# A change to a kernel

A Trainium2 kernel in Tile for eight cores. Each change is traced through the code before it is run; then its result is given, and at the end why.

## The inputs

From the reference program:

~~~python
D_MODEL = 1024
BATCH = 1
SEQ = 512
DEPTH = 2
N_A_LAYERS = DEPTH // 2
N_B_LAYERS = DEPTH - N_A_LAYERS
CONV_KERNEL = 31
HEAD_DIM = 64
N_HEADS = D_MODEL // HEAD_DIM
DILATED_GROUPS = ((128, 1), (512, 4), (2048, 16))
N_DGROUPS = len(DILATED_GROUPS)
GROUP_WIDTH = N_HEADS * HEAD_DIM
BLOCK = 128
ROPE_THETA = 10000.0
N_EXPERT_GROUPS = 4
EXPERTS_PER_GROUP = 4
N_EXPERTS = N_EXPERT_GROUPS * EXPERTS_PER_GROUP
TOP_K_INNER = 2
D_EXPERT = D_MODEL // 2
EPS = 1e-6
kernel_name = "yoco_conformer_dilated_attn_hmoe"
_drawn_inputs = setup_float32
def setup_float32(seed: int = 0) -> dict:
    key = jax.random.key(0)
    ks = jax.random.split(key, 24)
    f32 = jnp.float32
    D = D_MODEL
    def nrm(k, shape, fan_in):
        return jax.random.normal(k, shape, f32) * (fan_in ** -0.5)
    def gain(k, shape):
        return 1.0 + 0.05 * jax.random.normal(k, shape, f32)
    def bias(k, shape):
        return 0.02 * jax.random.normal(k, shape, f32)
    return {
        "x": jax.random.normal(ks[0], (BATCH, SEQ, D), f32),
        "a_norm": gain(ks[1], (N_A_LAYERS, D)),
        "a_w_in": nrm(ks[2], (N_A_LAYERS, D, 2 * D), D),
        "a_b_in": bias(ks[3], (N_A_LAYERS, 2 * D)),
        "a_w_dw": nrm(ks[4], (N_A_LAYERS, CONV_KERNEL, D), CONV_KERNEL),
        "a_b_dw": bias(ks[5], (N_A_LAYERS, D)),
        "a_ln_g": gain(ks[6], (N_A_LAYERS, D)),
        "a_ln_b": bias(ks[7], (N_A_LAYERS, D)),
        "a_w_out": nrm(ks[8], (N_A_LAYERS, D, D), D),
        "a_b_out": bias(ks[9], (N_A_LAYERS, D)),
        "kv_norm": gain(ks[10], (D,)),
        "w_kv": nrm(ks[11], (D, 2 * N_DGROUPS * GROUP_WIDTH), D),
        "b_norm": gain(ks[12], (N_B_LAYERS, D)),
        "b_w_q": nrm(ks[13], (N_B_LAYERS, D, N_DGROUPS * GROUP_WIDTH), D),
        "b_w_o": nrm(ks[14], (N_B_LAYERS, GROUP_WIDTH, D), GROUP_WIDTH),
        "ffn_norm": gain(ks[15], (DEPTH, D)),
        "router_group": nrm(ks[16], (DEPTH, D, N_EXPERT_GROUPS), D),
        "router_expert": nrm(ks[17], (DEPTH, N_EXPERT_GROUPS, D, EXPERTS_PER_GROUP), D),
        "w_gate": nrm(ks[18], (DEPTH, N_EXPERTS, D, D_EXPERT), D),
        "w_up": nrm(ks[19], (DEPTH, N_EXPERTS, D, D_EXPERT), D),
        "w_down": nrm(ks[20], (DEPTH, N_EXPERTS, D_EXPERT, D), D_EXPERT),
        "final_norm": gain(ks[21], (D,)),
    }
def setup_float32(seed=0):
    import zlib
    import numpy as np
    out = dict(_drawn_inputs(seed))
    spreads = {}
    factors = {'kv_norm': 3.571, 'b_norm': 8.0}
    for name, (base, spread) in spreads.items():
        noise = np.random.default_rng([zlib.crc32(name.encode()), seed]).standard_normal(out[name].shape)
        drawn = base * np.exp(spread * noise) if base else spread * noise
        out[name] = __import__('jax').numpy.asarray(drawn.astype(out[name].dtype))
    for name, factor in factors.items():
        out[name] = (out[name] * factor).astype(out[name].dtype)
    return out
def setup_inputs():
    return {k: jnp.asarray(v).astype(jnp.bfloat16) for k, v in setup_float32(0).items()}
~~~

## The kernel

This version passes the check below. Parts that the changes do not touch are left out, as marked.

~~~python
import ml_dtypes
import numpy as np
import concourse.bass as bass
from concourse import mybir
from contextlib import ExitStack
F16 = mybir.dt.float16
BF = mybir.dt.bfloat16
F32 = mybir.dt.float32
F32R = mybir.dt.float32r
I32 = mybir.dt.int32
ALU = mybir.AluOpType
AF = mybir.ActivationFunctionType
# ... lines 13 to 16 left out
def input_shard_spec():
    c8 = ("core_a", "core_b", "hbm")
    return {
        "a_w_dw": (None, None, c8),
        "a_b_dw": (None, c8),
# ... lines 22 to 25 left out
CW = {}
def _consts():
# ... lines 28 to 44 left out
        ("l2", (i[:, None] < 64) & (t[:, None] < t[None, :])),
        ("ones2", np.repeat(i[:, None] < 64, 128, axis=1)),
        ("sel", sel.reshape(128, 512)),
        ("blk", np.repeat(i[:, None] // 32 == np.arange(4)[None, :], 2, axis=1)),
        ("none", none), ("diag", diag), ("prev", prev), ("diag2", diag), ("m4", m4),
        ("diagT", diag.T), ("prevT", prev.T), ("m4T", m4.T),
    ]
    off = 0
    for n, a in parts:
        CW[n] = (off, a.shape[1])
        off += a.shape[1]
    big = np.concatenate([np.asarray(a, np.float32) for _, a in parts], 1).astype(ml_dtypes.bfloat16)
    pos = np.arange(512, dtype=np.float32)
    inv = (np.float32(10000.0) ** (-np.arange(0, 64, 2, dtype=np.float32) / np.float32(64))).astype(np.float32)
    ang = (pos[:, None] * inv[None, :]).astype(np.float32)
    cos, sin = np.cos(ang).T, np.sin(ang).T
    cs = np.concatenate([np.concatenate([cos] * 4, 0), np.concatenate([sin, -sin, sin, -sin], 0)], 1)
    return np.eye(128, dtype=np.float32).astype(ml_dtypes.bfloat16), big, cs.astype(np.float32)
def kernel(tc, ins, outs):
# ... lines 64 to 69 stand in the diff
    P = es.enter_context(tc.sbuf_pool(name="pers", bufs=1))
    PS = es.enter_context(tc.psum_pool(name="ps", bufs=7))
    PW = es.enter_context(tc.psum_pool(name="pw", bufs=1))
    pa = tc.sbuf_pool(name="pa", bufs=1, side="right")
    PA = pa
    pa = PA.__enter__()
    def ps(dt=F32, n=512):
        return PS.tile([128, n], dt, tag="ps", name="ps")
    def dump(name, ap, shape, dt=F32):
        if DBG is None:
            return
        d = DBG(name, shape, dt)
        SP.dma_start(out=d[:], in_=ap)
    def after(inst, dep):
        tc.add_manual_dep(inst.ins, dep.ins.name, mybir.DependencyInfo(mybir.DependencyClass.Sync, mybir.DependencyReason.DATA))
        return inst
    def rsqrt_bits(y, t, v):
        V.tensor_scalar(t.bitcast(I32), v.bitcast(I32), 1, None, op0=ALU.logical_shift_right)
        V.tensor_scalar(y.bitcast(I32), t.bitcast(I32), -1.0, float(0x5F3759DF), op0=ALU.mult, op1=ALU.add)
    def newton_col(pool, y, v, tag):
        n = y.shape[1]
        t = pool.tile([128, n], F32, tag=tag + "t", name="nt")
        hv = pool.tile([128, n], F32, tag=tag + "h", name="nh")
        rsqrt_bits(y, t[:], v)
        V.tensor_scalar(hv[:], v, -0.5, None, op0=ALU.mult)
        for _ in range(2):
            if n == 1:
                V.scalar_tensor_tensor(t[:], y, hv[:], y, ALU.mult, ALU.mult)
            else:
                V.tensor_tensor(t[:], y, y, ALU.mult)
                V.tensor_tensor(t[:], t[:], hv[:], ALU.mult)
# ... lines 101 to 121 stand in the diff
    SP.dma_start(out=sn[24:32, :], in_=ins["b_norm"][0].rearrange("(k p) -> k p", p=128))
    wout = P.tile([128, 8, 1024], BF, tag="wo", name="wout")
    wsr = ins["a_w_out"][0].rearrange("(k p) n -> p k n", p=128)
    xo = pa.tile([128, 512], BF, name="xo")
    for h in range(2):
        SP.dma_start(out=xo[64 * h:64 * h + 64, :], in_=ins["x"][0, bass.ds(pid * 64, 64), 512 * h:512 * h + 512])
    def bcast_row(src, name, pool=P):
        t = pool.tile([128, 512], BF, name=name)
        for h in range(2):
            SP.dma_start(out=t[64 * h:64 * h + 64, :], in_=src[:, 512 * h:512 * h + 512].broadcast_to([64, 512]))
        return t
    bo = bcast_row(ins["a_b_out"], "bo", pa)
    rg = P.tile([128, 4, 4, 4], BF, name="rg")
    re = P.tile([128, 2, 4, 2, 4, 4], BF, name="re")
    gj = P.tile([128, 4, 4], BF, name="gj")
    SP.dma_start(out=rg[:].rearrange("p a j g -> p a (j g)"), in_=ins["router_group"].rearrange("l (h p j) g -> p (l h) (j g)", p=128, j=4))
    SP.dma_start(out=gj[:], in_=ins["ffn_norm"].rearrange("l (h p j) -> p (l h) j", p=128, j=4))
    for l in range(2):
        SP.dma_start(out=re[:, l].rearrange("p g h j e -> p (g h) (j e)"), in_=ins["router_expert"][l].rearrange("g (h p j) e -> p (g h) (j e)", p=128, j=4))
    for q in range(4):
        SP.dma_start(out=wout[:, 2 * q:2 * q + 2, :], in_=wsr[:, 2 * q:2 * q + 2, :])
    SP.dma_start(out=cb[:], in_=nc.inline_tensor(cbig, name="k_big")[:])
    gff = [bcast_row(ins["ffn_norm"][l:l + 1, :], f"gff{l}") for l in range(2)]
    gfin = bcast_row(ins["final_norm"].rearrange("(o d) -> o d", o=1), "gfin")
    def alloc_moe(pool, l):
        return (pool.tile([128, 2, 8, 512], BF, name=f"wg{l}"), pool.tile([128, 2, 8, 512], BF, name=f"wu{l}"),
                pool.tile([128, 2, 4, 1024], BF, name=f"wd{l}"))
    def load_moe(w, l, which):
        res = []
        for j in range(2):
            for s in which:
                src = ins[("w_gate", "w_up", "w_down")[s]][l, j].rearrange("(k p) f -> p k f", p=128)
                nk = src.shape[1] // 2
                for q in range(2):
# ... lines 156 to 162 stand in the diff
    V.tensor_copy(onesr[:], onesf[:])
    ones16 = P.tile([128, 128], F16, name="ones16")
    V.memset(ones16[:], 1.0)
    wz = P.tile([128, 512], BF, name="wz")
    V.memset(wz[:], 1.0)
    identf = P.tile([128, 128], F32, name="identf")
    ident16 = P.tile([128, 128], F16, name="ident16")
    V.tensor_copy(identf[:], identb[:])
    G.tensor_copy(ident16[:], identb[:])
    iota = P.tile([128, 192, 16], F16, name="iota")
    def cc_(name):
        o, n = CW[name]
        return cb[:, o:o + n]
    wbank = PW.tile([128, 512], F32, name="wbank")
    def warm(n, dep=None):
        w = wbank
        for _ in range(n):
# ... lines 180 to 212 stand in the diff
    newton_col(pa, rstd4[:], vv[:], "n4")
# ... lines 214 to 219 stand in the diff
    csb = pa.tile([128, 8, 64], F32, name="csb")
    pgq = []
    for hf in range(2):
        cs = slice(256 * hf, 256 * hf + 256)
        pg, pq = ps(), ps()
        for k in range(8):
            T.matmul(pg[:, 0:256], lhsT=wr[:, k, 128:256], rhs=xT[:, k, cs], start=k == 0, stop=k == 7)
# ... lines 227 to 236 stand in the diff
        tg = pa.tile([128, 256], F32, tag="tg", name="tg", bufs=2)
        V.tensor_tensor(tg[:], pg[:, 0:256], rbc[:, cs], ALU.mult)
        th = pa.tile([128, 256], F32, tag="tha", name="tha", bufs=2)
# ... lines 240 to 256 stand in the diff
    V.tensor_scalar(gq[:], snT[:, 24:32], 0.125, None, op0=ALU.mult)
    pairf = P.tile([128, 128], F32, name="pairf")
    G.tensor_copy(pairf[:], cc_("pair"))
    rts = P.tile([128, 2, 2, 4, 20], F32, name="rts")
    for l in range(2):
        gb = gj[:, 2 * l:2 * l + 2, :].unsqueeze(3).broadcast_to([128, 2, 4, 4])
        G.tensor_tensor(rts[:, l, :, :, 0:4], rg[:, 2 * l:2 * l + 2], gb, ALU.mult)
        for g in range(4):
            G.tensor_tensor(rts[:, l, :, :, 4 + 4 * g:8 + 4 * g], re[:, l, g], gb, ALU.mult)
    xb = P.tile([128, 512], F32, name="xb")
    G.tensor_tensor(xb[:], xo[:], bo[:], ALU.add)
    def exchange(pairs, **kw):
        with tc.collective(replica_groups=RG, shared_outs=[d for d, _ in pairs], sems=len(pairs)) as cc:
            for (d, s), sem in zip(pairs, cc.sems):
                cc.remote_dma_broadcast_einops(d, s, remote_sem=sem, **kw)
            for (d, s), sem in zip(pairs, cc.sems):
                cc.wait_inc(sem, 16, acquire=[d])
    A2A = dict(rearrange="R p S f -> S p R f")
    AG = dict(repeat="R p f -> S p R f")
    x1 = P.tile([128, 512], F32, tag="xA", name="x1")
    with tc.sbuf_pool(name="ln", bufs=1) as L:
        cin = L.tile([128, 8, 64], F32, name="cin")
        exchange([(cin[:], csb[:])], **A2A)
        dump("cin", cin[:].rearrange("p a b -> p (a b)"), [128, 512])
        c2 = L.tile([128, 8, 128], F32R, name="c2")
        gate0 = A.activation(c2[:, :, 64:128], cin[:], AF.Square)
        V.tensor_copy(c2[:, :, 0:64], cin[:])
        pm = ps()
# ... lines 285 to 290 stand in the diff
        var = L.tile([128, 64], F32, name="var")
        warm(4, i_mu)
        V.scalar_tensor_tensor(var[:], pm[:, 64:128], 1.0 / 1024, mu2[:], ALU.mult, ALU.subtract)
        i_var = V.tensor_scalar(var[:], var[:], 0.0, 1e-6, op0=ALU.max, op1=ALU.add)
        rs = L.tile([128, 64], F32, name="rs")
        newton_col(L, rs[:], var[:], "n64")
        warm(2, i_var)
        d = L.tile([128, 8, 64], F32, name="d")
        th = L.tile([128, 8, 64], F32, name="thl")
        s = L.tile([128, 8, 64], F32, name="s")
# ... lines 301 to 314 stand in the diff
            V.tensor_tensor(slo[:, qs], s[:, qs], shi[:, qs], ALU.subtract)
            for pi, sx in enumerate((shi, slo)):
                for r in range(4 * q, 4 * q + 4):
                    for h in range(2):
                        T.matmul(px[64 * h:64 * h + 64, :], lhsT=sx[:, r, :], rhs=wout[:, r, 512 * h:512 * h + 512],
                                 start=(pi == 0 and r == 0), stop=(pi == 1 and r == 7))
# ... lines 321 to 337 stand in the diff
        A.activation(jk[:], x[:], AF.Square, accum_out=sq[:])
        pp = ps()
        T.matmul(pp[:, 0:1], lhsT=pairf[:], rhs=sq[:], start=True, stop=True)
        v = pool.tile([128, 1], F32, tag="rv", name="rv")
        V.tensor_scalar(v[:], pp[:, 0:1], 1e-6, None, op0=ALU.add)
# ... lines 343 to 349 stand in the diff
            sq = M.tile([128, 1], F32, name="rsq")
            A.activation(jk[:], x[:], AF.Square, accum_out=sq[:])
            hT2 = M.tile([128, 4, 2, 128], F32, tag="S", name="hT2")
            hv = x[:].rearrange("p (c j) -> p j c", j=4)
            for jj in range(2):
                pt = ps()
                for j in range(2):
                    T.transpose(pt[:, 128 * j:128 * j + 128], hv[:, 2 * jj + j, :], identf[:])
                src = pt[:, 0:256].rearrange("p (j h t) -> p j h t", j=2, h=2)
                for u in range(2):
                    (V.tensor_copy if jj == 0 else A.copy)(hT2[:, 2 * jj:2 * jj + 2, :, 64 * u:64 * u + 64], src)
            pr = ps()
            T.matmul(pr[:, 0:1], lhsT=pairf[:], rhs=sq[:], start=True, stop=True)
            rv = M.tile([128, 1], F32, name="rv")
            V.tensor_scalar(rv[:], pr[:, 0:1], 1e-6, None, op0=ALU.add)
            r = M.tile([128, 1], F32, name="rr")
            newton_col(M, r[:], rv[:], "n1")
            h16 = M.tile([128, 512], F16, name="h16")
            hall = M.tile([128, 8, 512], F16, tag="hall", name="hall")
            V.scalar_tensor_tensor(h16[:], x[:], r[:], gff[l][:], ALU.mult, ALU.mult)
            pl = ps()
# ... lines 371 to 378 left out
            warm(8, i_lg)
            gm = M.tile([128, 1], F32, name="gm")
            V.tensor_reduce(gm[:], lg[:, 0:4], axis=AX.X, op=ALU.max)
# ... lines 382 to 384 left out
            V.tensor_tensor(sel[:], lg[:, 4:20].rearrange("p (g e) -> p g e", g=4), pen[:].unsqueeze(2).broadcast_to([128, 4, 4]), ALU.add)
# ... lines 386 to 389 left out
            V.tensor_scalar(nm1[:], m8[:, 0:1], -1.0, None, op0=ALU.mult)
            ngm = M.tile([128, 1], F32, name="ngm")
            V.tensor_scalar(ngm[:], gm[:], -1.0, None, op0=ALU.mult)
            ee = M.tile([128, 16], F32, name="ee")
            A.activation(ee[:], self2, AF.Exp, bias=nm1[:])
            eg = M.tile([128, 4], F32, name="eg")
            sg = M.tile([128, 1], F32, name="sg")
            A.activation(eg[:], lg[:, 0:4], AF.Exp, bias=ngm[:], accum_out=sg[:])
            gt = M.tile([128, 16], F32, name="gt")
            sw = M.tile([128, 1], F32, name="sw")
            V.scalar_tensor_tensor(gt[:], self2, m8[:, 1:2], ee[:], ALU.is_ge, ALU.mult, accum_out=sw[:])
            den = M.tile([128, 1], F32, name="den")
            V.scalar_tensor_tensor(den[:], sw[:], 2.0, sg[:], ALU.mult, ALU.mult)
            V.reciprocal(den[:], den[:])
            gl = M.tile([128, 16], F32, name="gl")
            i_gl = V.tensor_scalar(gl[:], gt[:], den[:], None, op0=ALU.mult)
            warm(4, i_gl)
            gall = M.tile([128, 8, 16], F32, name="gall")
            exchange([(gall[:], gl[:])], **AG)
# ... lines 409 to 414 stand in the diff
            pp = ps()
# ... lines 416 to 423 stand in the diff
            yp = M.tile([128, 2, 8, 256], F16, name="yp")
            S = M.tile([128, 192, 16], F16, tag="S", name="S")
            def onehot(c0, c1, qq):
                n = c1 - c0
                V.tensor_tensor(S[:, c0:c1, :], iota[:, c0:c1, :], qq[:].unsqueeze(1).broadcast_to([128, n, 16]), ALU.is_equal)
            def body(C, add):
                nb = 1 if C == 128 else 2
                fb = 4 // nb
                hg = M.tile([128, 8, 2, C], F16, tag="hg", name="hg")
                for j4 in range(4):
                    pgs = [ps(), ps()]
                    for rr in range(8):
                        for h in range(2):
                            T.matmul(pgs[h][:, 0:2 * C], lhsT=hall[64 * h:64 * h + 64, rr, 128 * j4:128 * j4 + 128],
                                     rhs=S[64 * h:64 * h + 64, 0:C, 2 * rr:2 * rr + 2].rearrange("p c j -> p j c"), start=rr == 0, stop=rr == 7)
# ... lines 439 to 449 stand in the diff
                    for b in range(nb):
                        pg, pu = ps(), ps()
                        for wt, pd in ((wg, pg), (wu, pu)):
                            for f in range(fb):
# ... lines 454 to 510 stand in the diff
                                             rhs=yy[:, 512 * h + 256 * hc:512 * h + 256 * hc + 256],
                                             start=u == 0 and i_ == 0, stop=u == 1 and i_ == len(terms) - 1)
                        dst = yp[:, hc, rr:rr + 2, :].rearrange("p a b -> p (a b)")
                        if add:
                            V.tensor_tensor(dst, py[:], dst, ALU.add)
                        elif rr % 4 == 0:
# ... lines 517 to 535 stand in the diff
            for hc in range(2):
                for rr in range(8):
                    T.matmul(py[:, 256 * hc:256 * hc + 256], lhsT=ident16[:], rhs=yin[:, hc, rr, :], start=hc == 0 and rr == 0, stop=hc == 1 and rr == 7)
            V.tensor_tensor(xout[:], py[:], x[:], ALU.add)
# ... lines 540 to 547 stand in the diff
    x3 = P.tile([128, 512], F32, tag="xA", name="x3")
    wo = P.tile([128, 8, 1024], BF, tag="wo", name="wo")
    with tc.sbuf_pool(name="att", bufs=1, reuse_waits="tile") as M:
        def msk(name, n, rep):
            o, _ = CW[name]
            return cb[:, o:o + n].unsqueeze(1).broadcast_to([128, rep, n])
        r = rms_scale(M, x2)
        xn = M.tile([128, 512], F16, name="xn")
        V.tensor_scalar(xn[:], x2[:], r[:], None, op0=ALU.mult)
        pt = ps(F16, 512)
        for j in range(4):
            T.transpose(pt[:, 128 * j:128 * j + 128], xn[:, 128 * j:128 * j + 128], ident16[:])
        xnT = M.tile([128, 512], F16, name="xnT")
        V.tensor_copy(xnT[:], pt[:])
        xall = M.tile([128, 8, 512], F16, name="xall")
        exchange([(xall[:], xnT[:])], **AG)
        xa = xall[:].rearrange("p r (j h t) -> p r j h t", j=4, h=2)
        xph = M.tile([128, 8, 4, 128], F16, tag="big8", name="xph")
        xp = xall[:].rearrange("p r (j h i f) -> p j h f r i", j=4, h=2, f=4)
        for k in range(8):
            for p in range(4):
                e = (A.copy if p == 0 and k < 4 else G.tensor_copy)
                ev2 = e(xph[:, k, p, :].rearrange("p (r i) -> p r i", r=8), xp[:, k % 4, k // 4, p])
        wos = ins["b_w_o"][0].rearrange("(k p) n -> p k n", p=128)
        for q in range(4):
            after(SP.dma_start(out=wo[:, 2 * q:2 * q + 2, :], in_=wos[:, 2 * q:2 * q + 2, :]), ev2)
        for i_ in load_moe(mw1, 1, (0, 1, 2)):
            after(i_, ev2)
        qk = M.tile([128, 6, 512], F16, name="qk")
        ab = {}
        def rot(g):
            a, b = ab[g]
            pr = ps()
            T.matmul(pr[:], lhsT=cc_("perm"), rhs=b[:], start=True, stop=True)
            V.tensor_tensor(qk[:, g, :], pr[:], a[:], ALU.add)
        order = [0, 3, 1, 4, 2, 5]
        for n, g in enumerate(order):
            pq = ps()
            for k in range(8):
                T.matmul(pq[:], lhsT=wq[:, k, g, :], rhs=xa[:, :, k % 4, k // 4, :], start=k == 0, stop=k == 7)
            a = M.tile([128, 512], F16, tag="ra", name="ra", bufs=2)
            b = M.tile([128, 512], F16, tag="rb", name="rb", bufs=2)
            V.tensor_tensor(b[:], pq[:], ccst[:, 512:1024], ALU.mult)
            V.tensor_tensor(a[:], pq[:], ccst[:, 0:512], ALU.mult)
# ... lines 592 to 602 left out
        def max0(bp):
            bank = [ps(), ps()]
            for h in range(2):
                if bp == 0:
                    T.matmul(bank[h][:], lhsT=identb[:], rhs=cb[:, CW["none"][0]:CW["none"][0] + 512], start=True, stop=False)
                else:
                    T.matmul(bank[h][:], lhsT=identb[:], rhs=msk("prev", 256, 2), start=True, stop=False)
# ... lines 610 to 616 left out
            for h in range(2):
                V.tensor_reduce(mx0[:, 2 * bp:2 * bp + 2, h], bank[h][:].rearrange("p (u c) -> p u c", u=2), axis=AX.X, op=ALU.max)
        def max12(bp):
            bank = [ps(), ps()]
            for h in range(2):
                T.matmul(bank[h][:], lhsT=identb[:], rhs=msk("diag2", 256, 2), start=True, stop=False)
# ... lines 623 to 628 left out
            for h in range(2):
                V.tensor_reduce(mx12[:, h, 2 * bp:2 * bp + 2], bank[h][:].rearrange("p (u c) -> p u c", u=2), axis=AX.X, op=ALU.max)
        def val0(b):
            pv = ps()
            for k in range(8):
                for u in range(2):
                    T.matmul(pv[64 * u:64 * u + 64, 0:128], lhsT=xa[:, 2 * b + u, k % 4, k // 4, :], rhs=wq[:, k, 6, :], start=k == 0, stop=k == 7)
            A.copy(v0[:, b, :], pv[:, 0:128])
        def val12(p):
            pv = ps()
            for k in range(8):
                T.matmul(pv[:, 0:256], lhsT=xph[:, k, p, :], rhs=wq[:, k, 7:9, :].rearrange("p a b -> p (a b)"), start=k == 0, stop=k == 7)
            A.copy(v12[:, p, :], pv[:, 0:256])
# ... lines 642 to 655 left out
        o_, _ = CW["blk"]
        V.tensor_tensor(mxx[:].rearrange("q b h p -> q b (h p)"), mx12[:].rearrange("q h p -> q (h p)").unsqueeze(1).broadcast_to([128, 4, 8]),
                        cb[:, o_:o_ + 8].rearrange("q (b o) -> q b o", o=2)[:, :, 0:1].broadcast_to([128, 4, 8]), ALU.mult)
        pm = ps()
# ... lines 660 to 667 left out
        for h in range(2):
            V.tensor_tensor(D[:, h, 0:512].rearrange("p (b c) -> p b c", b=4), ident16[:].unsqueeze(1).broadcast_to([128, 4, 128]),
                            nm16[:, h, :].unsqueeze(2).broadcast_to([128, 4, 128]), ALU.mult)
        PT = M.tile([128, 2, 4, 512], F16, tag="big8", name="PT")
        for bi in range(4):
            bank = [ps(), ps()]
            for h in range(2):
                if bi < 2:
# ... lines 676 to 678 left out
                    T.matmul(bank[h][:], lhsT=identb[:], rhs=msk("diagT", 256, 2), start=False, stop=False)
                else:
                    T.matmul(bank[h][:], lhsT=ones16[:], rhs=D[:, h, 0:512].rearrange("p (i f) -> p f i", f=4), start=True, stop=False)
                    T.matmul(bank[h][:], lhsT=identb[:], rhs=msk(("diagT", "m4T")[bi - 2], 128, 4), start=False, stop=False)
            if bi < 2:
# ... lines 684 to 688 left out
                for h in range(2):
                    A.activation(PT[:, h, bi, :], bank[h][:], AF.Exp)
            else:
# ... lines 692 to 694 left out
                for h in range(2):
                    A.activation(PT[:, h, bi, :].rearrange("p (i f) -> p f i", f=4), bank[h][:].rearrange("p (f i) -> p f i", f=4), AF.Exp)
        pd = ps()
        n = 0
        for h in range(2):
            for b in range(4):
                terms = [PT[:, h, b // 2, 256 * (b % 2):256 * (b % 2) + 128], PT[:, h, 2, 128 * b:128 * b + 128], PT[:, h, 3, 128 * b:128 * b + 128]]
                if b:
                    k = b - 1
                    terms.append(PT[:, h, k // 2, 256 * (k % 2) + 128:256 * (k % 2) + 256])
                for i_, t_ in enumerate(terms):
                    T.matmul(pd[:, 4 * h + b:4 * h + b + 1], lhsT=t_, rhs=ones16[:, 0:1], start=i_ == 0, stop=i_ == len(terms) - 1)
                    n += 1
        po = ps()
# ... lines 709 to 724 left out
        V.tensor_tensor(D2[:], ident16[:].unsqueeze(1).broadcast_to([128, 8, 128]), rec16[:].unsqueeze(2).broadcast_to([128, 8, 128]), ALU.mult)
        pr = ps()
# ... lines 727 to 729 left out
        A.copy(rbs[:], pr[:])
# ... lines 731 to 735 left out
        px = ps()
        for rr in range(8):
            for h in range(2):
                T.matmul(px[64 * h:64 * h + 64, :], lhsT=call[:, rr, :], rhs=wo[:, rr, 512 * h:512 * h + 512], start=rr == 0, stop=rr == 7)
        V.tensor_tensor(x3[:], px[:], x2[:], ALU.add)
    dump("x3", x3[:], [128, 512])
    x4f = P.tile([128, 512], F32, tag="xB", name="x4f")
    moe(x3, x4f, 1, mw1)
    with tc.sbuf_pool(name="fin", bufs=1) as M:
        r = rms_scale(M, x4f)
        ob = M.tile([128, 512], BF, name="ob")
        V.scalar_tensor_tensor(ob[:], x4f[:], r[:], gfin[:], ALU.mult, ALU.mult)
        oall = M.tile([128, 8, 512], BF, name="oall")
        exchange([(oall[:], ob[:])], **AG)
        for h in range(2):
            (SP, A)[h].dma_start(out=out[0].rearrange("(r t) (h c) -> h t r c", r=8, h=2)[h], in_=oall[64 * h:64 * h + 64])
    es.close()
~~~

## The check

Each version is built for the chip and then run in the instruction-level simulator with its race detector on. The run must end, and the outputs must be finite and agree with the reference within bounds. A version can fail by a data race, a semaphore race, a deadlock, NaN or inf, wrong values, a read of memory that it has not written, or a refusal by the build. The simulator fills memory that was never written with NaN and refuses most reads of bytes that still belong to an earlier tile. Tile gives a tile its slot at its first write; tiles of one tag take their slots in the order in which the code first writes them, while other ready work may be reordered; a deadlock over slots is found when the kernel is built. The race detector takes semaphore waits and drains, with what follows from them, as order. Queue order serves between TensorE's matmuls and transposes, except in the row-tile case below; on another engine it does not order a compute instruction's write after an earlier compute instruction's read, whatever the distance. It also counts as data races, when nothing orders them, two engines on one PSUM bank and 32-partition quadrant, reads included; two matmuls from different row tiles of one tiling mode into one bank and quadrant; and two Pool instructions in which different Q7 cores both read or both write the same 16 partitions, the cores being counted from each operand's start partition. A wait on an engine's compute instruction covers its earlier compute instructions. Most reads of SBUF or PSUM bytes last written under another tensor's name are refused, padding included.

## Change 1, to the kernel above

~~~diff
--- before.py
+++ after.py
@@ -64,6 +64,7 @@
     nc = tc.nc
     V, A, G, T, SP = nc.vector, nc.scalar, nc.gpsimd, nc.tensor, nc.sync
     ET = mybir.EngineType
+    ENG = [ET.PE, ET.DVE, ET.Activation, ET.Pool, ET.SP]
     out = outs[0]
     eye, cbig, ccs = _consts()
     es = ExitStack()
@@ -101,21 +102,23 @@
             V.scalar_tensor_tensor(y, t[:], 1.5, y, ALU.add, ALU.mult)
     x4 = [pa.tile([128, 1024], BF, name=f"x4_{i}") for i in range(4)]
     win = pa.tile([128, 8, 256], BF, name="win")
-    sm = pa.tile([42, 128], BF, name="sm")
-    sn = pa.tile([32, 128], BF, name="sn")
+    sm = pa.tile([40, 128], BF, name="sm")
+    sn = pa.tile([34, 128], BF, name="sn")
     identb = P.tile([128, 128], BF, name="identb")
     cb = P.tile([128, cbig.shape[1]], BF, name="cb")
-    A.dma_start(out=identb[:], in_=nc.inline_tensor(eye, name="k_eye")[:])
-    for i in range(4):
-        SP.dma_start(out=x4[i][:], in_=ins["x"][0, 128 * i:128 * i + 128, :])
-    A.dma_start(out=sm[0:31, :], in_=ins["a_w_dw"][0])
-    A.dma_start(out=sm[34:42, :], in_=ins["a_norm"][0].rearrange("(k p) -> k p", p=128))
-    A.dma_start(out=sm[31:32, :], in_=ins["a_b_dw"][:, :])
     pid = nc.partition_id(engines=[ET.SP, ET.DVE])
     wsrc = ins["a_w_in"][0].rearrange("(k p) (s c) -> p k s c", p=128, s=2)
-    SP.dma_start(out=sm[32:34, :], in_=ins["a_b_in"][0].rearrange("(s c) -> s c", s=2)[:, bass.ds(pid * 128, 128)])
+    A.dma_start(out=x4[0][:], in_=ins["x"][0, 0:128, :])
+    SP.dma_start(out=x4[1][:], in_=ins["x"][0, 128:256, :])
+    A.dma_start(out=identb[:], in_=nc.inline_tensor(eye, name="k_eye")[:])
+    A.dma_start(out=sm[0:31, :], in_=ins["a_w_dw"][0])
+    A.dma_start(out=sm[32:40, :], in_=ins["a_norm"][0].rearrange("(k p) -> k p", p=128))
+    A.dma_start(out=sm[31:32, :], in_=ins["a_b_dw"][:, :])
     SP.dma_start(out=win[:, :, 128:256], in_=wsrc[:, :, 1, bass.ds(pid * 128, 128)])
     SP.dma_start(out=win[:, :, 0:128], in_=wsrc[:, :, 0, bass.ds(pid * 128, 128)])
+    SP.dma_start(out=x4[2][:], in_=ins["x"][0, 256:384, :])
+    SP.dma_start(out=x4[3][:], in_=ins["x"][0, 384:512, :])
+    SP.dma_start(out=sn[32:34, :], in_=ins["a_b_in"][0].rearrange("(s c) -> s c", s=2)[:, bass.ds(pid * 128, 128)])
     SP.dma_start(out=sn[0:8, :], in_=ins["a_ln_g"][0].rearrange("(k p) -> k p", p=128))
     SP.dma_start(out=sn[8:16, :], in_=ins["a_ln_b"][0].rearrange("(k p) -> k p", p=128))
     SP.dma_start(out=sn[16:24, :], in_=ins["kv_norm"].rearrange("(k p) -> k p", p=128))
@@ -156,7 +159,6 @@
                     res.append(SP.dma_start(out=w[s][:, j, nk * q:nk * q + nk], in_=src[:, nk * q:nk * q + nk]))
         return res
     mw0 = alloc_moe(P, 0)
-    load_moe(mw0, 0, (0, 1))
     onesf = P.tile([128, 128], F32, name="onesf")
     V.memset(onesf[:], 1.0)
     onesr = P.tile([128, 128], F32R, name="onesr")
@@ -180,33 +182,34 @@
             m = T.matmul(w[:], lhsT=wz[:, 0:128], rhs=wz[:], start=True, stop=True)
             if dep is not None:
                 after(m, dep)
-    warm(14)
-    pst = ps(BF, 128)
-    T.transpose(pst[:, 0:42], sm[:], identb[0:42, 0:42])
-    smT = P.tile([128, 42], F32, name="smT")
-    V.tensor_copy(smT[:], pst[:, 0:42])
-    dg = pa.tile([128, 31, 128], F32R, name="dg")
-    for k in range(31):
-        (V if k % 2 == 0 else G).tensor_scalar(dg[:, k, :], identf[:], smT[:, k:k + 1], 0.5, op0=ALU.mult, op1=ALU.mult)
-    hbg = P.tile([128, 1], F32, name="hbg")
-    V.tensor_scalar(hbg[:], smT[:, 33:34], 0.5, None, op0=ALU.mult)
+    warm(7)
     xT = pa.tile([128, 8, 512], F32R, name="xT")
     ssq = pa.tile([128, 4], F32, name="ssq")
     junk = pa.tile([128, 1024], BF, name="junk")
-    for i in range(4):
+    smT = P.tile([128, 40], F32, name="smT")
+    wr = pa.tile([128, 8, 256], F32R, name="wr")
+    def xtr(i):
         pt = ps(BF, 1024)
         for k in range(8):
             T.transpose(pt[:, 128 * k:128 * k + 128], x4[i][:, 128 * k:128 * k + 128], identb[:])
-        dst, src = xT[:, :, 128 * i:128 * i + 128], pt[:].rearrange("p (k c) -> p k c", k=8)
-        if i % 2 == 0:
-            V.tensor_copy(dst, src)
-        else:
-            A.copy(dst, src)
-    for i in range(4):
+        (V.tensor_copy if i % 2 == 0 else A.copy)(xT[:, :, 128 * i:128 * i + 128], pt[:].rearrange("p (k c) -> p k c", k=8))
+    xtr(0)
+    xtr(1)
+    pst = ps(BF, 128)
+    T.transpose(pst[:, 0:40], sm[:], identb[0:40, 0:40])
+    i_sm = V.tensor_copy(smT[:], pst[:, 0:40])
+    warm(3, i_sm)
+    for k in range(8):
+        V.tensor_scalar(wr[:, k, :], win[:, k, :], smT[:, 32 + k:33 + k], None, op0=ALU.mult)
+    xtr(2)
+    xtr(3)
+    for i in (0, 1, 3):
         A.activation(junk[:], x4[i][:], AF.Square, accum_out=ssq[:, i:i + 1])
-    wr = pa.tile([128, 8, 256], F32R, name="wr")
-    for k in range(8):
-        V.tensor_scalar(wr[:, k, :], win[:, k, :], smT[:, 34 + k:35 + k], None, op0=ALU.mult)
+    jk2 = pa.tile([128, 1024], BF, name="jk2")
+    V.scalar_tensor_tensor(jk2[:], x4[2][:], 1.0, x4[2][:], ALU.mult, ALU.mult, accum_out=ssq[:, 2:3])
+    dg = pa.tile([128, 31, 128], F32R, name="dg")
+    for k in range(31):
+        i_dg = G.tensor_scalar(dg[:, k, :], identf[:], smT[:, k:k + 1], 0.5, op0=ALU.mult, op1=ALU.mult)
     vv = pa.tile([128, 4], F32, name="vv")
     V.tensor_scalar(vv[:], ssq[:], 1.0 / 1024, 1e-6, op0=ALU.mult, op1=ALU.add)
     rstd4 = pa.tile([128, 4], F32, name="rstd4")
@@ -214,6 +217,12 @@
     dgr = pa.tile([128, 512], F32, name="dgr")
     for i in range(4):
         V.tensor_scalar(dgr[:, 128 * i:128 * i + 128], identf[:], rstd4[:, i:i + 1], None, op0=ALU.mult)
+    pst = ps(BF, 128)
+    T.transpose(pst[:, 0:34], sn[:], identb[0:34, 0:34])
+    snT = P.tile([128, 34], F32, name="snT")
+    V.tensor_copy(snT[:], pst[:, 0:34])
+    hbg = P.tile([128, 1], F32, name="hbg")
+    V.tensor_scalar(hbg[:], snT[:, 33:34], 0.5, None, op0=ALU.mult)
     rbc = pa.tile([128, 512], F32, name="rbc")
     up = pa.tile([128, 544], F32R, name="up")
     V.memset(up[:, 0:30].bitcast(F32), 0.0)
@@ -227,10 +236,9 @@
         for k in range(8):
             T.matmul(pq[:, 0:256], lhsT=wr[:, k, 0:128], rhs=xT[:, k, cs], start=k == 0, stop=k == 7)
         pgq.append((pg, pq))
-        if hf == 0:
-            psr = ps()
-            T.matmul(psr[:], lhsT=onesf[:], rhs=dgr[:], start=True, stop=True)
-            A.copy(rbc[:], psr[:])
+        psr = ps()
+        T.matmul(psr[:, 0:256], lhsT=onesf[:], rhs=dgr[:, cs], start=True, stop=True)
+        A.copy(rbc[:, cs], psr[:, 0:256])
     for hf in range(2):
         cs = slice(256 * hf, 256 * hf + 256)
         pg, pq = pgq[hf]
@@ -240,17 +248,13 @@
         A.activation(th[:], tg[:], AF.Tanh, bias=hbg[:], scale=0.5)
         ta = pa.tile([128, 256], F32, tag="ta", name="ta", bufs=2)
         V.tensor_tensor(ta[:], pq[:, 0:256], rbc[:, cs], ALU.mult)
-        V.tensor_scalar(ta[:], ta[:], smT[:, 32:33], None, op0=ALU.add)
+        V.tensor_scalar(ta[:], ta[:], snT[:, 32:33], None, op0=ALU.add)
         V.scalar_tensor_tensor(up[:, 30 + 256 * hf:286 + 256 * hf], th[:], 1.0, ta[:], ALU.add, ALU.mult)
         psc = ps()
         for k in range(31):
             T.matmul(psc[:, 0:256], lhsT=dg[:, k, :], rhs=up[:, 256 * hf + k:256 * hf + k + 256], start=k == 0, stop=k == 30)
         A.activation(csb[:].rearrange("p a b -> p (a b)")[:, cs], psc[:, 0:256], AF.Identity, bias=smT[:, 31:32])
-    G.iota(iota[:], [[1, 192], [0, 16]], base=1, channel_multiplier=0, allow_small_or_imprecise_dtypes=True)
-    pst = ps(BF, 128)
-    T.transpose(pst[:, 0:32], sn[:], identb[0:32, 0:32])
-    snT = P.tile([128, 32], F32, name="snT")
-    V.tensor_copy(snT[:], pst[:, 0:32])
+    after(G.iota(iota[:], [[1, 192], [0, 16]], base=1, channel_multiplier=0, allow_small_or_imprecise_dtypes=True), i_dg)
     lngb = P.tile([128, 16], F32, name="lngb")
     V.tensor_scalar(lngb[:], snT[:, 0:16], 0.5, None, op0=ALU.mult)
     gq = P.tile([128, 8], F32, name="gq")
@@ -285,6 +289,8 @@
         for r in range(8):
             T.matmul(pm[:, 0:128], lhsT=onesr[:], rhs=c2[:, r, :], start=r == 0, stop=r == 7)
         mu = L.tile([128, 64], F32, name="mu")
+        bl = L.tile([128, 8, 64], F32, name="bl")
+        G.tensor_copy(bl[:], lngb[:, 8:16].unsqueeze(2).broadcast_to([128, 8, 64]))
         i_mu = V.tensor_scalar(mu[:], pm[:, 0:64], 1.0 / 1024, None, op0=ALU.mult)
         mu2 = L.tile([128, 64], F32, name="mu2")
         V.tensor_tensor(mu2[:], mu[:], mu[:], ALU.mult)
@@ -301,14 +307,15 @@
         shi = L.tile([128, 8, 64], F16, name="shi")
         slo = L.tile([128, 8, 64], F16, name="slo")
         px = ps()
+        i_d = V.tensor_tensor(d[:], cin[:], mu[:].unsqueeze(1).broadcast_to([128, 8, 64]), ALU.subtract)
+        for r in range(8):
+            G.tensor_scalar(d[:, r, :], d[:, r, :], lngb[:, r:r + 1], None, op0=ALU.mult)
         for q in range(2):
             qs = slice(4 * q, 4 * q + 4)
-            i_d = V.tensor_tensor(d[:, qs], cin[:, qs], mu[:].unsqueeze(1).broadcast_to([128, 4, 64]), ALU.subtract)
-            V.tensor_tensor(d[:, qs], d[:, qs], rs[:].unsqueeze(1).broadcast_to([128, 4, 64]), ALU.mult)
+            i_d = V.tensor_tensor(d[:, qs], d[:, qs], rs[:].unsqueeze(1).broadcast_to([128, 4, 64]), ALU.mult)
+            V.tensor_tensor(d[:, qs], d[:, qs], bl[:, qs], ALU.add)
             if q == 0:
-                warm(5, i_d)
-            for r in range(4 * q, 4 * q + 4):
-                V.tensor_scalar(d[:, r, :], d[:, r, :], lngb[:, r:r + 1], lngb[:, 8 + r:9 + r], op0=ALU.mult, op1=ALU.add)
+                warm(4, i_d)
             A.activation(th[:, qs], d[:, qs], AF.Tanh)
             V.scalar_tensor_tensor(s[:, qs], th[:, qs], 1.0, d[:, qs], ALU.add, ALU.mult)
             A.copy(shi[:, qs], s[:, qs])
@@ -321,17 +328,12 @@
         V.tensor_tensor(x1[:], px[:], xb[:], ALU.add)
     dump("x1", x1[:], [128, 512])
     PA.__exit__(None, None, None)
-    for i_ in load_moe(mw0, 0, (2,)):
+    for i_ in load_moe(mw0, 0, (0, 1)):
         after(i_, gate0)
     PB = es.enter_context(tc.sbuf_pool(name="pb", bufs=1, side="right", reuse_waits="tile"))
     wq = PB.tile([128, 8, 9, 128], F16, name="wq")
     mw1 = alloc_moe(PB, 1)
     ccst = P.tile([128, 1024], F32, name="ccst")
-    qsrc = ins["b_w_q"][0].rearrange("(k p) (g c) -> p k g c", p=128, g=3)
-    ksrc = ins["w_kv"].rearrange("(k p) (g c) -> p k g c", p=128, g=6)
-    for g in range(9):
-        src = qsrc[:, :, g, bass.ds(pid * 128, 128)] if g < 3 else ksrc[:, :, g - 3, bass.ds(pid * 128, 128)]
-        after(SP.dma_start(out=wq[:, :, g, :].bitcast(BF), in_=src), gate0)
     def rms_scale(pool, x):
         jk = pool.tile([128, 512], F32, tag="rjk", name="rjk")
         sq = pool.tile([128, 1], F32, tag="rsq", name="rsq")
@@ -343,7 +345,7 @@
         r = pool.tile([128, 1], F32, tag="rr", name="rr")
         newton_col(pool, r[:], v[:], "n1")
         return r
-    def moe(x, xout, l, w):
+    def moe(x, xout, l, w, hook=None):
         wg, wu, wd = w
         with tc.sbuf_pool(name=f"moe{l}", bufs=1, reuse_waits="tile") as M:
             jk = M.tile([128, 512], F32, tag="th", name="rjk", bufs=2)
@@ -409,6 +411,8 @@
             dump(f"gall{l}", gall[:].rearrange("p a b -> p (a b)"), [128, 128])
             gs = M.tile([128, 16], F16, name="gs")
             event = V.tensor_copy(gs[:].rearrange("p (r j) -> p r j", j=2), gall[:, :, bass.ds(pid * 2, 2)])
+            if hook:
+                hook(event)
             mk = M.tile([128, 18], BF, name="mk")
             V.memset(mk[:, 16:18], 0.0)
             V.tensor_scalar(mk[:, 0:16], gs[:], 0.0, None, op0=ALU.is_gt)
@@ -416,8 +420,13 @@
             T.matmul(pp[:, 0:18], lhsT=cc_("l2"), rhs=mk[:], start=True, stop=False)
             for sft in range(1, 9):
                 T.matmul(pp[:, 2 * sft:18], lhsT=cc_("ones2"), rhs=mk[:, 0:18 - 2 * sft], start=False, stop=sft == 8)
-            cnt = M.tile([128, 1], I32, name="cnt")
+            cnt = M.tile([128, 1], F32, name="cnt")
             V.tensor_reduce(cnt[:], pp[:, 16:18], axis=AX.X, op=ALU.max)
+            cq = M.tile([128, 2], F32, name="cq")
+            cidx = M.tile([128, 1], I32, name="cidx")
+            V.tensor_scalar(cq[:, 0:1], cnt[:], 192.5, None, op0=ALU.is_gt)
+            V.tensor_scalar(cq[:, 1:2], cnt[:], 160.5, cq[:, 0:1], op0=ALU.is_gt, op1=ALU.add)
+            V.tensor_scalar(cidx[:], cnt[:], 128.5, cq[:, 1:2], op0=ALU.is_gt, op1=ALU.add)
             q = M.tile([128, 16], F16, name="q")
             i_q = V.scalar_tensor_tensor(q[:], pp[:, 0:16], 1.0, mk[:, 0:16], ALU.add, ALU.mult)
             warm(4, i_q)
@@ -439,11 +448,16 @@
                     A.copy(hg[:, j4].rearrange("p j c -> p (j c)"), pgs[0][:, 0:2 * C])
                     V.tensor_copy(hg[:, 4 + j4].rearrange("p j c -> p (j c)"), pgs[1][:, 0:2 * C])
                 sgt = M.tile([128, 16, 64], F16, tag="sgt", name="sgt")
-                y16 = M.tile([128, 2, 1024], F16, tag="y16", name="y16")
-                gsl = M.tile([128, 3], F32, tag="gsl", name="gsl")
-                if C == 192:
+                X = C - 128
+                Sg_ = M.tile([128, 192, 16], F16, tag="Sg", name="Sg")
+                Sg = Sg_[0:64]
+                V.tensor_tensor(Sg[:, 0:C, :], S[0:64, 0:C, :], gs[0:64].unsqueeze(1).broadcast_to([64, C, 16]), ALU.mult)
+                pt2 = ps(F16, 1024)
+                jobs = [(pt2[:, 64 * o:64 * o + 64], Sg[:, 0:128, o]) for o in range(16)]
+                if X:
                     sgb = M.tile([128, 8, 64], F16, tag="sgb", name="sgb")
-                    yb = M.tile([128, 1024], F16, tag="yb", name="yb")
+                    pt3 = ps(F16, 512)
+                    jobs += [(pt3[X * j:X * j + X, 64 * rr:64 * rr + 64], Sg[:, 128:C, 2 * rr + j]) for j in range(2) for rr in range(8)]
                 hids = []
                 for j in range(2):
                     hid = M.tile([128, 4, C], F16, tag="hid", name="hid", bufs=2)
@@ -454,57 +468,45 @@
                                 for k in range(8):
                                     T.matmul(pd[:, C * f:C * f + C], lhsT=wt[:, j, k, 128 * (fb * b + f):128 * (fb * b + f) + 128],
                                              rhs=hg[:, k, j, :], start=k == 0, stop=k == 7)
+                                if not (j == 0 and wt is wg):
+                                    for _ in range(6 if nb == 1 else (3 if X == 0 else 5)):
+                                        if jobs:
+                                            o_, i_ = jobs.pop(0)
+                                            T.transpose(o_, i_, ident16[0:64, 0:64])
                         n = C * fb
                         th = M.tile([128, 512], F32, tag="th", name="th", bufs=2)
                         A.activation(th[:, 0:n], pg[:, 0:n], AF.Tanh, scale=0.5)
                         V.scalar_tensor_tensor(th[:, 0:n], th[:, 0:n], 1.0, pg[:, 0:n], ALU.add, ALU.mult)
                         V.tensor_tensor(hid[:, fb * b:fb * b + fb].rearrange("p a b -> p (a b)"), th[:, 0:n], pu[:, 0:n], ALU.mult)
                     hids.append(hid)
-                pgl = ps()
-                for j in range(2):
-                    for rr in range(8):
-                        T.matmul(pgl[:, j:j + 1], lhsT=S[0:64, 0:128, 2 * rr + j], rhs=gs[0:64, 2 * rr + j:2 * rr + j + 1], start=rr == 0, stop=rr == 7)
-                pt2 = ps(F16, 1024)
-                for o in range(16):
-                    T.transpose(pt2[:, 64 * o:64 * o + 64], S[0:64, 0:128, o], ident16[0:64, 0:64])
-                V.tensor_copy(gsl[:, 0:2], pgl[:, 0:2])
+                assert not jobs
                 A.copy(sgt[:].rearrange("p a c -> p (a c)"), pt2[:])
-                if C == 192:
-                    pgl = ps()
-                    for j in range(2):
-                        for rr in range(8):
-                            T.matmul(pgl[64 * j:64 * j + 64, 0:1], lhsT=S[0:64, 128:192, 2 * rr + j], rhs=gs[0:64, 2 * rr + j:2 * rr + j + 1], start=rr == 0, stop=rr == 7)
-                    V.tensor_copy(gsl[:, 2:3], pgl[:, 0:1])
-                    pt2 = ps(F16, 1024)
-                    for rr in range(8):
-                        for j in range(2):
-                            T.transpose(pt2[64 * j:64 * j + 64, 64 * rr:64 * rr + 64], S[0:64, 128:192, 2 * rr + j], ident16[0:64, 0:64])
-                    A.copy(sgb[:].rearrange("p a c -> p (a c)"), pt2[:, 0:512])
-                def scale(h, dst, src, col):
-                    if h == 0:
-                        A.activation(dst, src, AF.Copy, scale=gsl[:, col:col + 1])
-                    else:
-                        V.tensor_scalar(dst, src, gsl[:, col:col + 1], None, op0=ALU.mult)
+                if X:
+                    A.copy(sgb[0:2 * X].rearrange("p a c -> p (a c)"), pt3[0:2 * X, :])
+                y16 = M.tile([128, 3, 1024], F16, tag="Sg", name="y16")
+                yb = y16[:, 2]
+                def evac(h, dst, src):
+                    (A.copy if h == 0 else V.tensor_copy)(dst, src)
                 for j in range(2):
                     for h in range(2):
                         py = ps()
                         for f in range(4):
                             T.matmul(py[:], lhsT=hids[j][:, f, 0:128], rhs=wd[:, j, f, 512 * h:512 * h + 512], start=f == 0, stop=f == 3)
-                        scale(h, y16[:, j, 512 * h:512 * h + 512], py[:], j)
-                if C == 192:
+                        evac(h, y16[:, j, 512 * h:512 * h + 512], py[:])
+                if X:
                     for h in range(2):
                         py = ps()
                         for f in range(4):
                             for j in range(2):
-                                T.matmul(py[64 * j:64 * j + 64, :], lhsT=hids[j][:, f, 128:192], rhs=wd[:, j, f, 512 * h:512 * h + 512], start=f == 0, stop=f == 3)
-                        scale(h, yb[:, 512 * h:512 * h + 512], py[:], 2)
+                                T.matmul(py[X * j:X * j + X, :], lhsT=hids[j][:, f, 128:C], rhs=wd[:, j, f, 512 * h:512 * h + 512], start=f == 0, stop=f == 3)
+                        evac(h, yb[0:2 * X, 512 * h:512 * h + 512], py[0:2 * X, :])
                 for hc in range(2):
                     for rr in range(0, 8, 2):
                         py = ps()
                         for u in range(2):
                             terms = [(sgt[:, 2 * (rr + u) + j, :], y16[:, j]) for j in range(2)]
-                            if C == 192:
-                                terms.append((sgb[:, rr + u, :], yb[:]))
+                            if X:
+                                terms.append((sgb[0:2 * X, rr + u, :], yb[0:2 * X]))
                             for i_, (lt, yy) in enumerate(terms):
                                 for h in range(2):
                                     T.matmul(py[64 * h:64 * h + 64, 256 * u:256 * u + 256], lhsT=lt,
@@ -517,19 +519,20 @@
                             A.copy(dst, py[:])
                         else:
                             V.tensor_copy(dst, py[:])
-            reg = nc.values_load(cnt[0:1, 0:1], min_val=0, max_val=512)
+            reg = nc.values_load(cidx[0:1, 0:1], min_val=0, max_val=3)
+            tc.switch_hint({e: reg for e in ENG}, 4, f"moe{l}")
             onehot(0, 128, q)
-            with tc.If(reg > 128) as cmp:
-                onehot(128, 192, q)
-                body(192, False)
-            with cmp.Else():
-                body(128, False)
-            with tc.If(reg > 192):
-                qq = M.tile([128, 16], F16, name="qq")
-                for c in range(3):
-                    V.tensor_scalar(qq[:], q[:], -192.0 - 128.0 * c, None, op0=ALU.add)
-                    onehot(0, 128, qq)
-                    body(128, True)
+            for arm in tc.Switch({e: reg for e in ENG}, 4, f"moe{l}"):
+                C = (128, 160, 192, 192)[arm]
+                if arm:
+                    onehot(128, C, q)
+                body(C, False)
+                if arm == 3:
+                    qq = M.tile([128, 16], F16, name="qq")
+                    for c in range(3):
+                        V.tensor_scalar(qq[:], q[:], -192.0 - 128.0 * c, None, op0=ALU.add)
+                        onehot(0, 128, qq)
+                        body(128, True)
             yin = M.tile([128, 2, 8, 256], F16, tag="hall", name="yin")
             exchange([(yin[:, hc], yp[:, hc]) for hc in range(2)], **A2A)
             py = ps()
@@ -540,8 +543,16 @@
         dump(f"xm{l}", xout[:], [128, 512])
         return event
     x2 = P.tile([128, 512], F32, tag="xB", name="x2")
-    ev = moe(x1, x2, 0, mw0)
-    after(SP.dma_start(out=ccst[:], in_=nc.inline_tensor(ccs, name="k_cs")[:]), ev)
+    def hook0(ev):
+        for i_ in load_moe(mw0, 0, (2,)):
+            after(i_, ev)
+        qsrc = ins["b_w_q"][0].rearrange("(k p) (g c) -> p k g c", p=128, g=3)
+        ksrc = ins["w_kv"].rearrange("(k p) (g c) -> p k g c", p=128, g=6)
+        for g in range(9):
+            src = qsrc[:, :, g, bass.ds(pid * 128, 128)] if g < 3 else ksrc[:, :, g - 3, bass.ds(pid * 128, 128)]
+            after(SP.dma_start(out=wq[:, :, g, :].bitcast(BF), in_=src), ev)
+        after(SP.dma_start(out=ccst[:], in_=nc.inline_tensor(ccs, name="k_cs")[:]), ev)
+    moe(x1, x2, 0, mw0, hook0)
     for k in range(8):
         V.tensor_scalar(wq[:, k, 0:3, :], wq[:, k, 0:3, :].bitcast(BF), gq[:, k:k + 1], None, op0=ALU.mult)
         V.tensor_scalar(wq[:, k, 3:9, :], wq[:, k, 3:9, :].bitcast(BF), snT[:, 16 + k:17 + k], None, op0=ALU.mult)
~~~

### Trace

1. The diff, hunk by hunk.
 - `ENG`: a list of five engines.
 - Loads: `sm` goes from 42 to 40 rows and `sn` from 32 to 34; `x` loads are split over A and SP; `a_b_in` moves to `sn[32:34]`.
 - `load_moe(mw0, 0, (0, 1))` leaves its early place.
 - Prologue: `xtr`, `smT` [128,40], all of `dg` on G, one square on V into `jk2`, `snT` [128,34] made earlier, `hbg` from `snT`.
 - `psr` is now made per half; `ta` adds `snT[:, 32:33]`; iota waits for `i_dg`.
 - LN: new `bl`, with the gain multiply on G.
 - After `PA` exits: `wg`/`wu` load; the `wq` loads move to a hook.
 - moe: `hook`, `cq`/`cidx`, `Sg` (tag shared with `y16`), `jobs`, X = 0/32/64.
 - `If` becomes a four-arm `Switch`. `hook0` loads `wd`, `wq` and `ccst`.

2. Are all rows of `sm` and `sn` written before their transposes? `sm`: 0:31 `a_w_dw`, 31 `a_b_dw`, 32:40 `a_norm`, 40 rows in all. `sn`: 0:8, 8:16, 16:24, 24:32, 32:34, 34 in all. Indices: `smT[:, 32 + k]` for k=0..7 reaches 39, the gains; `smT[:, 31:32]` is still the conv bias. `a_b_in` as (s c) puts s=0 at 32 and s=1 at 33, matching `ta` and `hbg`. `gq` (24:32) and `16 + k` are unmoved. Every byte and index agrees.

3. `jk2`: `V.scalar_tensor_tensor(... ALU.mult, ALU.mult, accum_out=ssq[:, 2:3])` gives x·1·x summed into fp32. The moe gate code relies on the same accumulated sum for `sw`. A writes columns 0, 1 and 3; together they fill `ssq`. `vv` on V reads A's columns, and Tile makes that semaphore.

4. `dg` on G: 31 instructions, start partition 0, SBUF operands, fp32 scalar pointers. Does Pool's lack of a barrier between cores matter? The Trainium skill's GPSIMD page says a Pool instruction may read stale bytes that another core wrote in the preceding one. Here every operand starts at partition 0, so core k touches only its own 16 partitions, and Tile still adds dependency waits. `after(G.iota, i_dg)` points backward on the same engine, so it makes no cycle.

5. PSUM in the prologue: tag "ps" has 7 slots. The hf loops write pg0, pq0, psr0, pg1, pq1, psr1, then psc. The psr tiles are freed by `A.copy`, which needs no later matmul. Four held tiles plus transient ones fit. `rbc[:, cs]` has both halves, 0:256 and 256:512, written before its readers.
 `warm(3, i_sm)` waits on the V copy of a transpose issued earlier on T, so there is no cycle; `wbank` is its own bank.

6. LN algebra: before, d = (c−mu)·rs·g + b. Now V computes c−mu, G multiplies by `lngb[:, r:r+1]` for r=0..7, V multiplies by `rs` and adds `bl`, which broadcasts `lngb[:, 8:16]`. The result is the same up to fp32 rounding. G touches no PSUM here. V→G→V on `d` is tracked by tile accesses.

7. Moved loads: `wg`/`wu` wait for `gate0`, an A instruction already past. `wd`, `wq` and `ccst` wait for `event`, the V copy after the `gall` exchange. Could SP's wait block that exchange? The hook is coded after the exchange and nothing before `event` consumes its loads. `wd` is first read in `body`; `wq` is read by V after moe; both come after the loads in code order. `wq` lies in `PB`, whose tiles may reuse `pa` bytes; `reuse_waits="tile"` was already there, and the loads now come later than before. `pid` exists on SP. `ev` has no remaining user outside the hook.

8. Arm index: cnt=128 gives 0; 129..160 gives 0+0+1=1; 161..192 gives 0+1+1=2; 193 and above gives 1+1+1=3. Widths are (128,160,192,192). Row 0 has the expert total because `mk[:, 16:18]` is zero and the shifted `ones2` sums cover all 16 columns. The int32 conversion is of exact small integers. Arm 3 then covers 193..576 with three 128 blocks, enough for 512 tokens.

9. Are all `jobs` popped? C=128: 16 jobs; slots exclude j=0 with wg, leaving 3·4=12, and 6 each pops 6, 6, 4. C=160 or 192: 32 jobs; slots are 4 at j=0 and 8 at j=1, 5 each, so the seventh pop takes the last 2. The assert holds. The transposes come after a closed k loop and go to the banks of `pt2` and `pt3`. The Trainium skill's PSUM page says a 2-byte transpose clears the bank's bits and overwrites, so sharing `pt2` among 16 of them loses no data. Runs are 64 unit-step fp16 columns at even starts.

10. X=32 tail: `Sg[:, 128:160, o]` is [64,32], transposed to `pt3[32*j:32*j+32, 64*rr...]`: start partitions 0 and 32, legal column tiles, all with row tile 0. `sgb[0:64]` copies 64 rows × 512 columns, all written. `py[32*j:32*j+32]` uses `hids[j][:, f, 128:160]`, 32 columns, quadrants 0 and 1, so each j's `start` clears only its own quadrant. Final sum: two K=128 terms and one K=64 term at row 0; the K=64 one is another tiling mode, not another row tile of the same one. Start occurs at u=0, i_=0 for each h; u=1's columns find clear bits and overwrite. Rows X·j+c agree between `sgb` and `yb`. Widths: 2·160=320 and 160·2=320 fp32 fit one bank.

11. Tag "Sg": `Sg_` is 192·16·2=6144 bytes, `y16` 3·1024·2=6144. With one slot, does `y16` wait on something later? Sg's readers are the transposes, all emitted before y16's first write, so it is released. `y16[:, j]` is fully written over 128 rows; `yb` is read only in rows 0:2X, which `evac` writes. In arm 3 the next body's `Sg` waits for y16's matmul readers, also earlier. No stale read follows.

12. PSUM slots in `body`: `pt2` and `pt3` stay live while `pg`/`pu` rotate: 2 + 2 or 4, at most 6 needed at once. A's copies of `pt2`/`pt3` depend on T's earlier transposes and on nothing later in the code. No cycle.

13. Gates: before, rows of y were scaled by `gsl`; now `Sg = S*gs`, one fp16 value per one-hot, so the product is the same and no finer rounding is lost than fp16 already gives. `gs[0:64]` holds the per-token gates and S rows 0:64 the same tokens. All V operands start in quadrant 0.

14. Space: moe drops 4096+2048+12 and adds 6144+8+4, with padding of tens of bytes at most. `jk2` in the prologue and `bl` in the LN stage add 2 KiB each, where the printed tiles stay well below the limit. The full moe sum needs left-out widths.

15. Weighing: no fault was met. The riskiest new access is `y16` taking Sg's slot, closed by `assert not jobs` before its first write. The use of `tc.Switch` and `switch_hint` rests on the builder. The forecast is a pass.

Verdict before the run: it passes the check (chance of passing: 85 in 100).

### Result

The version passed the check.

## Why change 1 passed

A near version read memory that it had not written, or went out of bounds:

~~~text
concourse.bass_interp.WorkerFailure: Worker process crashed during simulation: 1 (exit code 1), 2 (exit code 1), 3 (exit code 1), 4 (exit code 1), 5 (exit code 1), 6 (exit code 1), 7 (exit code 1), 8 (exit code 1)
Worker 1 raised RuntimeError: Attempt to read data for sbuf tensor wd0_164 (id: 26) accessed memory that's uninitialized
(The other workers' errors are in this exception's `raised`, and on stderr.)
~~~

From that version to this one:

~~~diff
--- before.py
+++ after.py
@@ -346,5 +346,5 @@
         newton_col(pool, r[:], v[:], "n1")
         return r
-    def moe(x, xout, l, w):
+    def moe(x, xout, l, w, hook=None):
         wg, wu, wd = w
         with tc.sbuf_pool(name=f"moe{l}", bufs=1, reuse_waits="tile") as M:
@@ -412,4 +412,6 @@
             gs = M.tile([128, 16], F16, name="gs")
             event = V.tensor_copy(gs[:].rearrange("p (r j) -> p r j", j=2), gall[:, :, bass.ds(pid * 2, 2)])
+            if hook:
+                hook(event)
             mk = M.tile([128, 18], BF, name="mk")
             V.memset(mk[:, 16:18], 0.0)
@@ -542,13 +544,14 @@
         return event
     x2 = P.tile([128, 512], F32, tag="xB", name="x2")
-    ev = moe(x1, x2, 0, mw0)
-    for i_ in load_moe(mw0, 0, (2,)):
-        after(i_, ev)
-    qsrc = ins["b_w_q"][0].rearrange("(k p) (g c) -> p k g c", p=128, g=3)
-    ksrc = ins["w_kv"].rearrange("(k p) (g c) -> p k g c", p=128, g=6)
-    for g in range(9):
-        src = qsrc[:, :, g, bass.ds(pid * 128, 128)] if g < 3 else ksrc[:, :, g - 3, bass.ds(pid * 128, 128)]
-        after(SP.dma_start(out=wq[:, :, g, :].bitcast(BF), in_=src), ev)
-    after(SP.dma_start(out=ccst[:], in_=nc.inline_tensor(ccs, name="k_cs")[:]), ev)
+    def hook0(ev):
+        for i_ in load_moe(mw0, 0, (2,)):
+            after(i_, ev)
+        qsrc = ins["b_w_q"][0].rearrange("(k p) (g c) -> p k g c", p=128, g=3)
+        ksrc = ins["w_kv"].rearrange("(k p) (g c) -> p k g c", p=128, g=6)
+        for g in range(9):
+            src = qsrc[:, :, g, bass.ds(pid * 128, 128)] if g < 3 else ksrc[:, :, g - 3, bass.ds(pid * 128, 128)]
+            after(SP.dma_start(out=wq[:, :, g, :].bitcast(BF), in_=src), ev)
+        after(SP.dma_start(out=ccst[:], in_=nc.inline_tensor(ccs, name="k_cs")[:]), ev)
+    moe(x1, x2, 0, mw0, hook0)
     for k in range(8):
         V.tensor_scalar(wq[:, k, 0:3, :], wq[:, k, 0:3, :].bitcast(BF), gq[:, k:k + 1], None, op0=ALU.mult)
~~~

The easiest place to break is the moved load of `wd`, the third weight tile of layer 0. `load_moe(mw0, 0, (0, 1))` after `PA.__exit__` leaves it unwritten, and `body` reads it as `rhs=wd[:, j, f, 512 * h:512 * h + 512]`. Tile derives dependencies from accesses in the order in which the code makes them, so a read made before its load has nothing to wait for.

The near version ran `ev = moe(x1, x2, 0, mw0)` first and only then `load_moe(mw0, 0, (2,))`, since `ev` is what `moe` returns. The matmuls inside `moe` therefore preceded every write of that tile. Its message names `wd0_164` as uninitialized, which is that tile; the reading instruction is not named, but is likely one of those matmuls.

In the passing version `hook(event)` sits right after `event`, before `tc.Switch`. `hook0` makes the `wd` load first, still held by `after(i_, ev)`, and the reads in `body` then depend on it. `wq` and `ccst` are read only after `moe`, so the near version's order did not hurt them. In the kernel before the change, `for i_ in load_moe(mw0, 0, (2,))` stood ahead of the `moe` call. The deciding rule is Tile's; the code and the message bear it out.

On a chip. No chip run of this version is shown, and a pass in the simulator leaves that open.

The trace in hindsight. The forecast was right. Step 7 decided it: "`wd` is first read in `body`" and the loads come earlier in code order. The last step named `y16` in Sg's slot as the riskiest access, although the near version's run broke on `wd0`. Step 14's "well below the limit" had no total behind it, and step 15 left `tc.Switch` to the builder; the pass settles, for the build and the simulator, that the tiles fit and that the `Switch` is accepted.

To carry over. When a load is moved to wait on an event produced inside a function, check that the load is also coded before that function's first read of the tile: a manual dependency delays a load but does not place it ahead of reads already made.
